# A change to a kernel

A Trainium2 kernel in Tile. Each change is traced through the code before it is run; then its result is given, and at the end why.

## The inputs

From the reference program:

~~~python
D_MODEL = 1024
BATCH = 1
SEQ = 512
DEPTH = 2
CTX_LEN = 256
GRID_W = 64
N_MIXERS = 3
E_BRANCH = 2 * D_MODEL
MLA_HEADS = D_MODEL // 64
MLA_NOPE = 128
MLA_ROPE = 64
MLA_V = 128
MLA_WIDTH = MLA_HEADS * MLA_V
MLA_Q_RANK = D_MODEL // 4
MLA_KV_RANK = D_MODEL // 8
MLA_SPLITS = (MLA_Q_RANK, MLA_Q_RANK + MLA_KV_RANK, MLA_Q_RANK + MLA_KV_RANK + MLA_ROPE)
MLA_IN = MLA_Q_RANK + MLA_KV_RANK + MLA_ROPE + MLA_WIDTH
ROPE_BASE = 10000.0
Q_BLOCK = 128
S5_GROUP = 16
S5_GROUPS = E_BRANCH // S5_GROUP
S5_STATE = 64
S5_CHUNK = 128
DT_MIN = 0.001
DT_MAX = 0.1
CONV_WIDTH = 31
CONV_PAD = CONV_WIDTH // 2
DEEPNORM_ALPHA = (2.0 * DEPTH) ** 0.25
DEEPNORM_BETA = (8.0 * DEPTH) ** -0.25
NORM_EPS = 1e-6
kernel_name = "hybrid_mla_s5_conformer_dit_block"
~~~

The reference program's inputs, by name, type and shape:

~~~text
x: float32 [1, 512, 1024]
c: float32 [1, 1024]
ctx: float32 [1, 256, 1024]
c_ctx: float32 [1024]
w_mod: float32 [2, 1024, 3072]
b_mod: float32 [2, 3072]
ln_g: float32 [2, 1024]
ln_b: float32 [2, 1024]
mla_w_in: float32 [1, 1024, 2496]
mla_q_norm: float32 [1, 256]
mla_kv_norm: float32 [1, 128]
mla_w_uq: float32 [1, 256, 3072]
mla_w_uk: float32 [1, 128, 16, 128]
mla_w_uv: float32 [1, 128, 16, 128]
mla_w_out: float32 [1, 2048, 1024]
s5_w_in: float32 [1, 1024, 4096]
s5_lam_re: float32 [1, 2, 128, 64]
s5_lam_im: float32 [1, 2, 128, 64]
s5_log_dt: float32 [1, 2, 128]
s5_b_re: float32 [1, 2, 128, 64, 16]
s5_b_im: float32 [1, 2, 128, 64, 16]
s5_c_re: float32 [1, 2, 128, 16, 64]
s5_c_im: float32 [1, 2, 128, 16, 64]
s5_d: float32 [1, 2048]
s5_w_glu: float32 [1, 2048, 4096]
s5_b_glu: float32 [1, 4096]
s5_w_out: float32 [1, 2048, 1024]
cv_w_in: float32 [0, 1024, 6144]
cv_dw: float32 [0, 31, 2048]
cv_dw_b: float32 [0, 2048]
cv_ln_g: float32 [0, 2048]
cv_ln_b: float32 [0, 2048]
cv_w_out: float32 [0, 2048, 1024]
~~~

## The kernel

This version passes the check below. Parts that the changes do not touch are left out, as marked.

~~~python
import itertools
from contextlib import ExitStack
import concourse.bass as bass
import concourse.tile as tile
from concourse import mybir
from concourse._compat import with_exitstack
from concourse.masks import make_identity
F32 = mybir.dt.float32
F32R = mybir.dt.float32r
I32 = mybir.dt.int32
AF = mybir.ActivationFunctionType
ALU = mybir.AluOpType
AX = mybir.AxisListType
PSUM = bass.MemoryType.PSUM
DRAM = bass.MemoryType.DRAM
P = 128
D = 1024
KC = D // P
TL, TC = 512, 256
T = TL + TC
NT = T // P
HEADS = 16
SCALE = 192.0 ** -0.5
ALPHA = 4.0 ** 0.25
EPS = 1e-6
@with_exitstack
def hybrid_mla_s5(ctx, tc, I, O):
    nc = tc.nc
    def mkpool(**k):
        return tc.tile_pool(**k) if k.get("space") == DRAM else tc.tile_pool(reuse_waits="tile", **k)
    pe, dve, act, pool, sp = nc.tensor, nc.vector, nc.scalar, nc.gpsimd, nc.sync
    def f(ap):
        return ap.bitcast(F32)
# ... lines 34 to 37 left out
    ident = const.tile([P, P], F32, name="ident")
    make_identity(nc, ident)
    ones = const.tile([P, P], F32, name="ones")
    dve.memset(ones, 1.0)
    cT = const.tile([P, KC, 2], F32, name="cT")
    sp.dma_start(out=cT, in_=I["cT"])
    sT = const.tile([P, KC, 2], F32, name="sT")
# ... lines 45 to 47 left out
    bmod = const.tile([P, 2, 24], F32, name="bmod")
    pool.dma_start(out=bmod, in_=I["bmod"])
    nrm = const.tile([P, 3], F32, name="nrm")
    pool.dma_start(out=nrm, in_=I["nrm"])
    def split(hi, lo, src):
        return act.copy(hi, src).ins, dve.tensor_sub(lo, src, f(hi)).ins
    def wsplit(wp, src, n=1024):
        raw = wp.tile([P, n], F32, name="wraw", bufs=2)
        sp.dma_start(out=raw, in_=src)
        hi = wp.tile([P, n], F32R, name="whi")
        lo = wp.tile([P, n], F32R, name="wlo")
        split(hi, lo, raw)
        return hi, lo
    def half_split(src, hi, lo):
        act.activation(hi, src, AF.Copy, scale=0.5)
        dve.scalar_tensor_tensor(lo, src, 0.5, f(hi), op0=ALU.mult, op1=ALU.subtract)
        return hi, lo
    def mm3(ps, lh, ll, rh, rl, first, last):
        pe.matmul(ps, lh, rh, start=first, stop=False)
        pe.matmul(ps, lh, rl, start=False, stop=False)
        pe.matmul(ps, ll, rh, start=False, stop=last)
    LC = ((0, TL), (TL, T))
    FIRST = (0, 3, 4)
    modc, gtrow = {}, {}
    def mod_steps(blocks, wt, ps, work, n):
        mps = ps.tile([P, 512], F32, name="modps", bufs=2)
        rows = work.tile([P, 512], F32, name=f"modrow{n}", bufs=1)
        loaded = {}
        def load(kc):
            loaded[kc] = [wt()[:, :512] for _ in blocks]
            for w, (layer, c0) in zip(loaded[kc], blocks):
                sp.dma_start(out=w, in_=I["w_mod"][layer, kc * P:(kc + 1) * P, c0:c0 + 512])
        def step(kc):
            for j, w in enumerate(loaded.pop(kc)):
                pe.matmul(mps[32 * j:32 * j + 2, :], sT[:, kc, :], w, start=(kc == 0), stop=(kc == KC - 1))
            if kc == KC - 1:
                dve.memset(rows, 0.0)
                for j in range(4):
                    act.copy(rows[32 * j:32 * j + 2, :], mps[32 * j:32 * j + 2, :])
        return rows, [(lambda kc=kc: load(kc), lambda kc=kc: step(kc)) for kc in range(KC)]
    def ss_blocks(layer):
        return [(layer, 512 * j) for j in range(4)]
    GT_BLOCKS = [(layer, 2048 + 512 * j) for layer in range(2) for j in range(2)]
    def mod_ss(layer, rows, ps):
        cps = ps.tile([P, 512], F32, name="mm")[:, :32].rearrange("p (b j s) -> p b j s", j=4, s=2)
        sel = ident.rearrange("p (j x) -> p j x", x=32)[:, :, 0:2]
        for b in range(4):
            pe.matmul(cps[:, b, :, :], rows[:, P * b:P * (b + 1)], sel, start=True, stop=True)
        cps = cps.rearrange("p b j s -> p j b s")
        m = const.tile([P, 16, 2], F32, name=f"modc{layer}")
        dve.tensor_tensor(m.rearrange("p (j b) s -> p j b s", b=4), cps,
                          bmod[:, layer, 0:16].rearrange("p (j b) -> p j b", b=4).unsqueeze(3).broadcast_to([P, 4, 4, 2]),
                          op=ALU.add)
        dve.tensor_scalar_add(m[:, 8:16, :], m[:, 8:16, :], 1.0)
        modc[layer] = m
    def mod_gt(rows, work):
        for layer in range(2):
            gtrow[layer] = dram.tile([2, D], F32, name=f"gtd{layer}")
        for j, (layer, c0) in enumerate(GT_BLOCKS):
            q = slice(32 * j, 32 * j + 2)
            c = slice(c0 - 2048, c0 - 1536)
            br = work.tile([P, 512], F32, name="wmod", bufs=2)
            sp.dma_start(out=br[q, :], in_=I["bgt"][layer, c].unsqueeze(0).broadcast_to([2, 512]))
            dve.tensor_add(br[q, :], br[q, :], rows[q, :])
            sp.dma_start(out=gtrow[layer][:, c], in_=br[q, :])
    def newton_rsqrt(y, t, ms):
        act.activation(y, ms, AF.Abs_reciprocal_sqrt)
        dve.tensor_mul(t, y, y)
        dve.tensor_mul(t, t, ms)
        dve.tensor_scalar(t, t, -0.5, 1.5, op0=ALU.mult, op1=ALU.add)
        dve.tensor_mul(y, y, t)
    ws, order = {}, {}
    lo_, up_ = slice(0, 64), slice(64, 128)
    G = []
    GR, NCH = 128, 32
    lamd = dram.tile([P, 5, 3, GR], F32, name="lamd")
    pind = dram.tile([8, GR, 2, P], F32, name="pind")
    pwd = dram.tile([P, 2, 8, GR], F32, name="pwd")
    ccid = dram.tile([P, 3, GR], F32, name="ccid")
    wod = [dram.tile([P, 4, 2, P], F32, name=f"wod{i}") for i in range(NCH)]
    kd = dram.tile([GR, 16, 240], F32, name="kd")
    def s5_params(take, mm):
        def slots(k):
            return take()[:, :k * GR].rearrange("p (s g) -> p s g", g=GR)
        arena = [slots(6) for _ in range(3)]
        n = [0]
        def new():
            n[0] += 1
            return arena[n[0] // 6 % 3][:, n[0] % 6, :]
        def tt(a, b, op):
            o = new()
            dve.tensor_tensor(o, a, b, op=op)
            return o
        def ts(a, s1, op0, s2=None, op1=None):
            o = new()
            if s2 is None:
                dve.tensor_scalar(o, a, s1, None, op0=op0)
            else:
                dve.tensor_scalar(o, a, s1, s2, op0=op0, op1=op1)
            return o
        def stt(a, s, b, op0, op1):
            o = new()
            dve.scalar_tensor_tensor(o, a, s, b, op0=op0, op1=op1)
            return o
        A, S, M = ALU.add, ALU.subtract, ALU.mult
        T1, T2, keep, pk = slots(6), slots(6), slots(6), slots(6)
        def hold(i, a):
            dve.tensor_copy(T1[:, i, :], a)
            return T1[:, i, :]
        MAGIC = 12582912.0
        def rnd(a):
            return ts(a, MAGIC, A, MAGIC, S)
        def exp(x):
            x = ts(x, -104.0, ALU.max, 89.0, ALU.min)
            k = rnd(ts(x, 1.4426950408889634, M))
            r = stt(k, -0.693359375, x, M, A)
            r = stt(k, 2.12194440e-4, r, M, A)
            q = ts(r, 1.0 / 5040.0, M)
            for c in (1.0 / 720.0, 1.0 / 120.0, 1.0 / 24.0, 1.0 / 6.0, 0.5, 1.0):
                q = stt(q, c, r, A, M)
            k = ts(ts(k, 127.0, A, 0.0, ALU.max), 255.0, ALU.min, 8388608.0, M)
            ki = T2[:, 5, :].bitcast(I32)
            dve.tensor_copy(ki, k)
            return stt(q, 1.0, f(ki), A, M)
        def cossin(x):
# ... lines 173 to 195 left out
            return co, so
        def cmul(dr, di, ar, ai, br, bi, t1, t2, eng=dve):
            eng.tensor_tensor(t1, ar, br, op=M)
            eng.tensor_tensor(t2, ai, bi, op=M)
            eng.tensor_tensor(dr, t1, t2, op=S)
            eng.tensor_tensor(t1, ar, bi, op=M)
            eng.tensor_tensor(t2, ai, br, op=M)
            eng.tensor_tensor(di, t1, t2, op=A)
# ... lines 204 to 220 left out
        dve.tensor_tensor(den, den, tt(lim, lim, M), op=A)
# ... lines 222 to 228 left out
        t1, t2 = T1[:, 0, :], T2[:, 0, :]
# ... lines 230 to 267 left out
    def s5_chunk(work, mm, c, pw, cci, half, dcol, eyek):
        gs = slice(4 * c, 4 * c + 4)
        cb = work.tile([P, 4, 2, 32], F32, name="cb", bufs=2)
        sp.dma_start(out=cb, in_=I["CB"][:, gs])
        wo = work.tile([P, 4, 2, P], F32, name="wo", bufs=2)
        t1 = work.tile([P, 4, 8, 16], F32, name="wt1", bufs=1)
        t2 = work.tile([P, 4, 8, 16], F32, name="wt2", bufs=1)
# ... lines 275 to 278 left out
        pool.tensor_tensor(t2, ci, pi, op=ALU.mult)
        pool.tensor_tensor(wr, t1, t2, op=ALU.subtract)
        pool.tensor_tensor(t1, cr, pi, op=ALU.mult)
        pool.tensor_tensor(t2, ci, pr, op=ALU.mult)
        pool.tensor_tensor(wi, t1, t2, op=ALU.add)
        sp.dma_start(out=wod[c], in_=wo)
        b1 = work.tile([P, 4, 2, 16], F32, name="b1", bufs=1)
        b2 = work.tile([P, 4, 2, 16], F32, name="b2", bufs=1)
# ... lines 287 to 291 left out
        dve.tensor_tensor(b1, b1, b2, op=ALU.add)
        bk = work.tile([P, 4, 2, 48], F32, name="bk", bufs=1)
        dve.memset(bk[:, :, :, 32:48], 0.0)
        for d in range(2):
            act.activation(bk[:, :, :, 16 * d:16 * d + 16], b1, AF.Copy, scale=half[:, d:d + 1])
        o = mm(P)
        for r in range(2):
            for q in range(4):
                pe.matmul(o[32 * q:32 * q + 32, :], bk[:, q, r, 0:32], wo[:, q, r, :], start=(r == 0), stop=False)
        for r in range(2):
            for q in range(4):
                pe.matmul(o[32 * q:32 * q + 32, 0:16], bk[:, q, r, 16:48], wo[:, q, r, 112:128],
                          start=False, stop=(r == 1))
        ks = work.tile([P, P], F32, name="ks", bufs=2)
        act.copy(ks, o)
        dve.scalar_tensor_tensor(ks[:, 0:16], eyek, dcol[:, c:c + 1], ks[:, 0:16], op0=ALU.mult, op1=ALU.add)
        for q in range(4):
# ... lines 309 to 313 left out
    def win_load(c, pt, bt):
        gs = slice(4 * c, 4 * c + 4)
        sp.dma_start(out=pt, in_=pind[:, gs].rearrange("i g r x -> i (g r x)").unsqueeze(1).broadcast_to([8, 16, 1024]))
        sp.dma_start(out=bt, in_=I["Bc"][:, gs].rearrange("c g r x -> c (g r x)").unsqueeze(0).broadcast_to([8, 16, 1024]))
    def win_make(eng, pt, bt, t1, t2):
        pr, pi, br, bi = pt[:, :, 0], pt[:, :, 1], bt[:, :, 0], bt[:, :, 1]
        eng.tensor_tensor(t1, pr, br, op=ALU.mult)
        eng.tensor_tensor(t2, pi, bi, op=ALU.mult)
        eng.tensor_tensor(br, pi, br, op=ALU.mult)
        eng.tensor_tensor(bi, pr, bi, op=ALU.mult)
        eng.tensor_tensor(pr, t1, t2, op=ALU.add)
        eng.tensor_tensor(pi, br, bi, op=ALU.subtract)
    loaded = []
    def win_early(tables, scratch, engs, more):
        while stores:
            c, pt = stores.pop()
            wid[c] = dram.tile([P, 4, 2, P], F32, name=f"wid{c}")
            sp.dma_start(out=wid[c], in_=pt)
        this = loaded.pop() if loaded else None
        if early and more:
            loaded.append((early.pop(0), *tables()))
# ... lines 335 to 339 left out
    with ExitStack() as ctx_:
        qkv = ctx_.enter_context(mkpool(name="qkv", bufs=1))
        cs = qkv.tile([P, 2, TL], F32, name="cs")
        K1 = qkv.tile([P, T], F32R, name="K1")
        K2 = qkv.tile([P, T], F32R, name="K2")
        Ch = qkv.tile([P, T], F32R, name="Ch")
        Cl = qkv.tile([P, T], F32R, name="Cl")
        Vh = qkv.tile([P, NT, P], F32R, name="Vh")
        Vl = qkv.tile([P, NT, P], F32R, name="Vl")
        Qh = [qkv.tile([P, T], F32R, name=f"Qh{i}") for i in range(2)]
        Ql = [qkv.tile([P, T], F32R, name=f"Ql{i}") for i in range(2)]
        ls = ctx_.enter_context(mkpool(name="l_s", bufs=1))
        def t768(dtype=F32):
            return ls.tile([P, T], dtype, name="t768", bufs=4)
        def t512():
            return ls.tile([P, 512], F32, name="wmod", bufs=2)
        lmm, lw = [None], [None]
        ropes, hd = {}, {}
        def qp(turn_=itertools.cycle(("modrow0", "modrow1"))):
            return ls.tile([P, 512], F32, name=next(turn_))
        def stack(src, dst0, dst1, sl):
            act.copy(dst0[lo_, sl], src[lo_])
            act.copy(dst1[up_, sl], src[up_])
            dve.tensor_sub(dst0[up_, sl], src[lo_], f(dst0)[lo_, sl])
            dve.tensor_sub(dst1[lo_, sl], src[up_], f(dst1)[up_, sl])
        def rope_steps(hp):
            st = {}
            def load():
                raw = qp()
                sp.dma_start(out=raw, in_=I["uqr"][hp])
                st["w"] = lw[0]("whi"), lw[0]("wlo")
                split(*st["w"], raw)
                ropes[hp] = [(t768(F32R), ls.tile([P, TL], F32R, name=f"xp{e}", bufs=2))
                             for e in range(2)]
            def up(v, a, b):
                wh, wl = st["w"]
                o = lmm[0](b - a)
                for kc in range(2):
                    k = slice((2 * v + kc) * P, (2 * v + kc + 1) * P)
                    mm3(o, wh[:, k], wl[:, k], Qh[kc][:, a:b], Ql[kc][:, a:b], kc == 0, kc == 1)
                return o
            def plain():
                load()
                (f0, _), (f1, _) = ropes[hp]
                o = up(0, 0, TL)
                stack(o, f0, f1, slice(0, TL))
                st["q"] = qp()
                dve.tensor_mul(st["q"], o, cs[:, 0, :])
            def plain_ctx():
                (f0, _), (f1, _) = ropes[hp]
                stack(up(0, TL, T), f0, f1, slice(TL, T))
            def turned():
                (_, p0), (_, p1) = ropes[hp]
                t2 = qp()
                dve.tensor_mul(t2, up(1, 0, TL), cs[:, 1, :])
                dve.tensor_add(st["q"], st["q"], t2)
                stack(st["q"], p0, p1, slice(0, TL))
            return [plain, plain_ctx, turned]
        def abs_steps(h):
            st = hd.setdefault(h, {})
            def fold():
                wa = t512()
                sp.dma_start(out=wa, in_=I["absw"][h])
                st["u"] = ls.tile([P, P], F32R, name="uh", bufs=1), ls.tile([P, P], F32R, name="ul", bufs=1)
                split(*st["u"], wa[:, 384:512])
                st["a"] = ls.tile([P, 2, P], F32R, name="ah", bufs=1), ls.tile([P, 2, P], F32R, name="al", bufs=1)
                o = lmm[0](256).rearrange("p (a b) -> p a b", b=P)
                for i in range(2):
                    pe.matmul(o[:, i, :], wa[:, i * P:(i + 1) * P], wa[:, 256:384], start=True, stop=True)
                split(*st["a"], o)
                st["q"] = [ls.tile([P, T], F32R, name=n) for n in (("qd0", "qd1"), ("ckv", "kr"))[h % 2]]
            def absorb(a, b):
                ah, al = st["a"]
                qh, ql = st["q"]
                o = lmm[0](b - a)
                for kc in range(2):
                    mm3(o, ah[:, kc, :], al[:, kc, :], Qh[kc][:, a:b], Ql[kc][:, a:b], kc == 0, kc == 1)
                split(qh[:, a:b], ql[:, a:b], o)
            return [fold, lambda: absorb(0, TL), lambda: absorb(TL, T)]
        def prep(h):
            s = abs_steps(h)
            if h % 2 == 0:
                r = rope_steps(h // 2)
                return [[s[0], r[0]], [s[1]], [r[1], s[2]], [r[2]], []]
            return [[s[0]], [s[1]], [s[2]], [], []]
        with mkpool(name="in_h", bufs=KC) as hp, mkpool(name="in_w", bufs=3) as wp, \
                mkpool(name="in_p", bufs=6, space=PSUM) as ps:
            work = ls
            def mm(n=512):
                return ps.tile([P, 512], F32, name="mm")[:, :n]
            lmm[0], lw[0] = mm, lambda n: wp.tile([P, 1024], F32R, name=n)[:, :512]
            hh, hl, first = [], [], {}
            modc[0] = const.tile([P, 16, 2], F32, name="modc0")
            sel = work.tile([P, 2, 2], F32, name="sel")
            row1 = work.tile([P, 512], F32, name="modrow1", bufs=1)
# ... lines 435 to 438 left out
            dve.tensor_add(sel, i4[:, 0:2, 0:2], i4[:, 2:4, 0:2])
            wtile = itertools.cycle(["G"] * 16 + ["qd0", "qd1", "ckv", "kr"] + ["G"] * 4)
            def mod_part(q):
                mps = ps.tile([P, 512], F32, name="modps", bufs=2)
                rows = work.tile([P, 512], F32, name="modrow0", bufs=1)[:, :256]
                for k0, k1 in ((0, 3), (3, 6), (6, 8)):
                    ws_ = []
                    for j in range(2):
                        n = next(wtile)
                        w = (gv if n == "G" else work).tile([P, T], F32, name=n)[:, :256 * (k1 - k0)].rearrange("p (k c) -> p k c", c=256)
                        c0 = 1024 * j + 256 * q
                        src = I["w_mod"][0, k0 * P:k1 * P, c0:c0 + 256]
                        sp.dma_start(out=w, in_=src.rearrange("(k p) c -> p k c", p=P))
                        ws_.append(w)
                    for kc in range(k0, k1):
                        for j in range(2):
                            g = 32 * (j + 2 * (kc % 2))
                            pe.matmul(mps[g:g + 32, :256], sTw[:, kc, :], ws_[j][:, kc - k0, :],
                                      start=(kc < 2), stop=(kc >= KC - 2))
                dve.tensor_copy(rows, mps[:, :256])
                cps = mps[:, 256:264].rearrange("p (b j s) -> p b j s", j=2, s=2)
                for b in range(2):
                    pe.matmul(cps[:, b], rows[:, P * b:P * (b + 1)], sel, start=True, stop=True)
                m = modc[0].rearrange("p (j b) s -> p j b s", b=8)[:, :, 2 * q:2 * q + 2]
                bias = bmod[:, 0, 0:16].rearrange("p (j b) -> p j b", b=8)[:, :, 2 * q:2 * q + 2]
# ... lines 464 to 467 left out
            def h_load(kc):
                xt = t768()
                last_x[0] = sp.dma_start(out=xt, in_=I["xT"][:, kc, :]).ins
                return xt
            def h_make(kc, xt):
                for s, (a, b) in enumerate(LC):
                    act.activation(xt[:, a:b], xt[:, a:b], AF.Identity, scale=modc[0][:, 8 + kc, s:s + 1],
                                   bias=modc[0][:, kc, s:s + 1])
                h1 = hp.tile([P, T], F32R, name="hh")
                h2 = hp.tile([P, T], F32R, name="hl")
                dve.tensor_copy(h1, xt)
                dve.tensor_sub(h2, xt, f(h1))
                hh.append(h1)
                hl.append(h2)
            def proj_mm(os, w, kcs, parts):
                wh, wl = w
                for o, (a, b) in zip(os, parts):
                    for kc in kcs:
                        k = slice(kc * P, (kc + 1) * P)
                        mm3(o, wh[:, k], wl[:, k], hh[kc][:, a:b], hl[kc][:, a:b], kc == 0, kc == KC - 1)
            def proj(m, parts=LC):
                if m in first:
                    return first.pop(m)
                w = wsplit(wp, I["win0"][m])
                out = [mm(b - a) for a, b in parts]
                proj_mm(out, w, range(KC), parts)
                return out
# ... lines 495 to 524 left out
            def both(dst, pss):
                for o, (a, b) in zip(pss, LC):
                    act.copy(dst[:, a:b], o)
            ckv = work.tile([P, T], F32, name="ckv", bufs=1)
            kr = work.tile([P, T], F32, name="kr", bufs=1)
# ... lines 530 to 533 left out
            for i in range(2):
                q = work.tile([P, T], F32, name=f"qd{i}", bufs=1)
# ... lines 536 to 542 left out
            def gate_w():
                if len(G) + len(wg) < HEADS:
                    wg.append(wsplit(wp, I["win0"][5 + len(G) + len(wg)]))
            def gate(m):
                w = wg.pop(0)
                G.append(gv.tile([P, T], F32, name="G"))
                gate_w()
                for a, b in LC:
                    o = mm(b - a)
                    proj_mm([o], w, range(KC), [(a, b)])
                    yield 1
                    act.activation(G[m][:, a:b], o, AF.Tanh, scale=0.5)
                    dve.scalar_tensor_tensor(G[m][:, a:b], G[m][:, a:b], 1.0, o, op0=ALU.add, op1=ALU.mult)
            gate_w()
            gate0 = gate(0)
            rms([ckv], [2], 128)
            tmp = t768()[:, :TL]
            dve.tensor_mul(tmp, pss[0], cs[:, 1, :])
            dve.tensor_add(kr[:, 0:TL], kr[:, 0:TL], tmp)
            next(gate0)
            rms(qd, [0, 1], 256)
            act.copy(K1[lo_], kr[lo_])
            act.copy(K2[up_], kr[up_])
            dve.tensor_sub(K2[lo_], kr[lo_], f(K1)[lo_])
            dve.tensor_sub(K1[up_], kr[up_], f(K2)[up_])
            dve.tensor_copy(Ch, ckv)
            dve.tensor_sub(Cl, ckv, f(Ch))
            for j in range(2):
                tp = mm(384)
                for i in range(3):
                    pe.transpose(tp[:, i * P:(i + 1) * P], ckv[:, (3 * j + i) * P:(3 * j + i + 1) * P], ident)
                tp = tp.rearrange("p (a b) -> p a b", b=P)
                split(Vh[:, 3 * j:3 * j + 3, :], Vl[:, 3 * j:3 * j + 3, :], tp)
            for i in range(2):
                dve.tensor_copy(Qh[i], qd[i])
                dve.tensor_sub(Ql[i], qd[i], f(Qh[i]))
            turn_ = itertools.cycle(("qd0", "qd1", "ckv", "kr", "wmod", "wmod", "t768", "t768"))
            def wt():
                n = next(turn_)
                if n == "wmod":
                    return t512()
                return t768() if n == "t768" else work.tile([P, T], F32, name=n, bufs=1)
# ... lines 585 to 587 left out
            ends = {8: lambda: mod_gt(rows1, work), 16: lambda: mod_ss(1, rows2, ps)}
            ready, done = [], itertools.count(1)
            def mod_more():
                n = next(done)
                ends.get(n - 2, lambda: None)()
                if ready:
                    ready.pop()()
                for load, step in itertools.islice(steps, 1):
                    load()
                    ready.append(step)
            par = s5_params(lambda: gv.tile([P, T], F32, name="G"), mm)
            next(par)
            prep0 = dict(zip(range(11, HEADS), prep(0)))
            for m in range(HEADS):
                for _ in gate0 if m == 0 else gate(m):
                    mod_more()
                for fn in prep0.pop(m, ()):
                    fn()
                if m >= 1:
                    next(par, None)
                    next(par, None)
        with mkpool(name="at_s", bufs=2) as work, mkpool(name="at_p", bufs=2, space=PSUM) as ps, \
                mkpool(name="at_sc", bufs=2, space=PSUM) as ps_sc, \
                mkpool(name="at_tr", bufs=2, space=PSUM) as ps_tr:
            def mm(n=512):
                return ps.tile([P, 512], F32, name="mm")[:, :n]
            lmm[0], lw[0] = mm, lambda n: work.tile([P, 512], F32R, name=n, bufs=1)
            units = [(h, u) for h in range(HEADS) for u in range(5)]
            un = [{} for _ in units]
            def score(i):
                h, u = units[i]
                qh, ql = hd[h]["q"]
                xf, xp = ropes[h // 2][h % 2]
                half, kx, kh = (lo_, K2, K1) if h % 2 == 0 else (up_, K1, K2)
                sc = ps_sc.tile([P, 1024], F32, name="sc")
                un[i]["sc"] = sc
                for o, tt, a, b, xr in (((sc[:, 0:TL], u, 0, TL, xp), (sc[:, TL:T], u, TL, T, xf)) if u < 4 else
                                        ((sc[:, 0:TC], 4, TL, T, xf), (sc[:, 512:512 + TC], 5, TL, T, xf))):
                    ts = slice(tt * P, (tt + 1) * P)
                    pe.matmul(o, qh[:, ts], Ch[:, a:b], start=True, stop=False)
                    pe.matmul(o, qh[:, ts], Cl[:, a:b], start=False, stop=False)
                    pe.matmul(o, ql[:, ts], Ch[:, a:b], start=False, stop=False)
                    pe.matmul(o, xr[half, ts], kh[half, a:b], start=False, stop=False)
                    pe.matmul(o, xr[:, ts], kx[:, a:b], start=False, stop=True)
            def softmax(i):
                h, u = units[i]
                sc = un[i]["sc"]
                parts = [(sc[:, 0:T], 0, T)] if u < 4 else [(sc[:, 0:TC], 0, TC), (sc[:, 512:512 + TC], TC, 2 * TC)]
                p = work.tile([P, T], F32, name="p", bufs=2)
                un[i]["p"] = p
                for s, a, b in parts:
                    mx = work.tile([P, 4], F32, name="mx", bufs=6)
                    dve.reduce_max(mx[:, 0:1], s, axis=AX.X)
                    dve.tensor_scalar_mul(mx[:, 1:2], mx[:, 0:1], -SCALE)
                    act.activation(p[:, a:b], s, AF.Exp, bias=mx[:, 1:2], scale=SCALE, accum_out=mx[:, 2:3])
                    dve.reciprocal(mx[:, 3:4], mx[:, 2:3])
                    act.activation(p[:, a:b], p[:, a:b], AF.Copy, scale=mx[:, 3:4])
            def turn(i):
                h, u = units[i]
                p = un[i]["p"]
                if u in (0, 2, 4):
                    un[i]["pt"] = work.tile([P, NT, 256], F32R, name="pth"), work.tile([P, NT, 256], F32R, name="ptl")
                else:
                    un[i]["pt"] = un[i - 1]["pt"]
                pth, ptl = un[i]["pt"]
                if u < 4:
                    es = slice((u % 2) * P, (u % 2 + 1) * P)
                    todo = [([0, 1, 2], slice(0, 3), es), ([3, 4, 5], slice(3, 6), es)]
                else:
                    todo = [([0, 1], slice(0, 2), slice(0, P)), ([2, 3], slice(0, 2), slice(P, 2 * P))]
                for cols, js, es in todo:
                    tp = ps_tr.tile([P, 512], F32, name="tr")[:, :384].rearrange("p (a b) -> p a b", b=P)
                    for n, j in enumerate(cols):
                        pe.transpose(tp[:, n, :], p[:, j * P:(j + 1) * P], ident)
                    split(pth[:, js, es], ptl[:, js, es], tp[:, :len(cols), :])
            def values(i):
                h, u = units[i]
                pth, ptl = un[i]["pt"]
                nk, k0 = (NT, 0) if u < 4 else (2, 4)
                o = mm(256)
                for j in range(nk):
                    mm3(o, Vh[:, k0 + j, :], Vl[:, k0 + j, :], pth[:, j, :], ptl[:, j, :], j == 0, j == nk - 1)
                un[i]["o"] = work.tile([P, 256], F32R, name="oh"), work.tile([P, 256], F32R, name="ol")
                split(*un[i]["o"], o)
            def up_values(i):
                h, u = units[i]
                o = mm(256)
                mm3(o, *hd[h]["u"], *un[i]["o"], True, True)
                v = G[h][:, (u // 2) * 256:(u // 2 + 1) * 256]
                dve.tensor_mul(v, o, v)
                un[i].clear()
            half = work.tile([P, 2], F32, name="half", bufs=1)
            sp.dma_start(out=half, in_=I["half"])
            dcol = work.tile([P, NCH], F32, name="dcol", bufs=1)
            eyek = work.tile([P, 16], F32, name="eyek", bufs=1)
            sp.dma_start(out=dcol, in_=I["dcol"])
            sp.dma_start(out=eyek, in_=I["eyek"])
            pw = work.tile([P, 2, 8, GR], F32, name="pw", bufs=1)
            cci = work.tile([P, 3, GR], F32, name="cci", bufs=1)
            sp.dma_start(out=pw, in_=pwd)
            sp.dma_start(out=cci, in_=ccid)
            LAST = 3 * NCH // 2
            score(0)
            softmax(0)
            for i, (h, u) in enumerate(units + [(HEADS, 0), (HEADS, 0)]):
                if i + 1 < len(units):
                    if u == 0:
                        nxt = prep(h + 1) if h + 1 < HEADS else [[]] * 5
                    score(i + 1)
                if i < len(units):
# ... lines 698 to 709 left out
                if i == len(units) - 8:
                    raw = t512()
                    sp.dma_start(out=raw, in_=I["wout0"][0, :, 0:512])
                    ws[0, 0] = [ls.tile([P, 512], F32R, name=f"xp{e}", bufs=2) for e in range(2)]
                    split(*ws[0, 0], raw)
                    v_first = half_split(G[0], t768(F32R), t768(F32R))
                if i == LAST:
                    btp = work.tile([P, 2, 4, 2, P], F32, name="pw", bufs=1)
                if LAST < i < len(units) - 1 and i % 3 != 0:
                    win_early(lambda: (work.tile([P, 4, 2, P], F32, name="wo", bufs=2), btp[:, len(early) % 2]),
                              lambda: [work.tile([P, 4, P], F32, name=f"wt{k}", bufs=1) for k in (1, 2)], [pool],
                              i < len(units) - 7)
    x1d = dram.tile([TL, D], F32, name="x1d")
    lnc = const.tile([P, 2, KC], F32, name="lnc")
    sp.dma_start(out=lnc, in_=I["lnc"])
    aff = const.tile([P, 2, KC, 2], F32, name="aff")
# ... lines 726 to 730 left out
    def pools(*ps):
        es = ExitStack()
        return es, [es.enter_context(mkpool(**p)) for p in ps]
    def norm_cols(work, st):
        mv = work.tile([P, 5], F32, name="bnmv", bufs=2)
        dve.bn_aggr(mv[:, 0:2], st)
        dve.tensor_scalar_add(mv[:, 2:3], mv[:, 1:2], EPS)
        newton_rsqrt(mv[:, 3:4], mv[:, 4:5], mv[:, 2:3])
        return mv[:, 0:1], mv[:, 3:4]
    ps = ctx.enter_context(mkpool(name="ps", bufs=4, space=PSUM))
    ps2 = [ctx.enter_context(mkpool(name=f"ps2{i}", bufs=1, space=PSUM)) for i in range(2)]
    def bank():
        return ps.tile([P, 512], F32, name="mm")
    def two(i):
        return ps2[i % 2].tile([P, 2, 512], F32, name="mm2")
    def six():
        t = two(0)
        return [bank() for _ in range(4)] + [t[:, 0], t[:, 1]]
    oes, (owp, v2p, ap_, xp) = pools(
        dict(name="o_w", bufs=7), dict(name="o_v2", bufs=8), dict(name="o_a", bufs=NT), dict(name="o_x", bufs=3))
    v1es, (v1p,) = pools(dict(name="o_v1", bufs=8))
    vs = []
    def wload(n, h):
        raw = owp.tile([P, 512], F32, name="wraw", bufs=2)
        sp.dma_start(out=raw, in_=I["wout0"][h, :, 512 * n:512 * (n + 1)])
        wh = owp.tile([P, 512], F32R, name="whi")
        wl = owp.tile([P, 512], F32R, name="wlo")
        order[n, h] = split(wh, wl, raw)
        ws[n, h] = (wh, wl)
    def out_mm(o, tt, h, n):
        ts = slice(tt * P, (tt + 1) * P)
        v = v_first if (h, n) == (0, 0) else vs[h]
        mm3(o, v[0][:, ts], v[1][:, ts], *ws[n, h], h == 0, h == HEADS - 1)
    o = six()
    wl = [(n, h) for n in range(2) for h in range(HEADS)][1:]
    def wahead(n):
        for _ in range(n):
            if wl:
                wload(*wl.pop(0))
    def values_to(n):
        for h in range(len(vs), min(n, HEADS)):
            vp = v1p if h < 8 else v2p
            with ExitStack() as es:
                for ins in order.get((0, h - 0), ()):
                    es.enter_context(tc.issue_after(ins))
                vs.append(half_split(G[h], vp.tile([P, T], F32R, name="vh"), vp.tile([P, T], F32R, name="vl")))
    wahead(2)
    values_to(2)
    def win_c(more=True):
        win_early(lambda: [wcp.tile([P, 4, 2, P], F32, name=n, bufs=3) for n in ("pt", "bt")],
                  lambda: [wcp.tile([P, 4, P], F32, name=f"t{i}") for i in range(2)], [pool, dve], more)
# ... lines 782 to 787 left out
        for tt in range(NT):
# ... lines 789 to 791 left out
    acc = [ap_.tile([P, 512], F32, name="acc") for _ in range(NT)]
    for tt in range(NT):
        act.copy(acc[tt], o[tt])
    def res_load(tt, n):
        c = slice(512 * n, 512 * n + 512)
        if (n, tt // 4) not in gates0:
            g = gates0[n, tt // 4] = xp.tile([P, 512], F32, name="g", bufs=2)
            sp.dma_start(out=g, in_=gtrow[0][tt // 4:tt // 4 + 1, c].broadcast_to([P, 512]))
        x = xp.tile([P, 512], F32, name="x")
        sp.dma_start(out=x, in_=I["xp"][tt * P:(tt + 1) * P, c])
        return x, gates0[n, tt // 4]
# ... lines 803 to 805 left out
    for h in range(HEADS):
# ... lines 807 to 810 left out
        if h < 9:
            if h % 2:
                win_c()
            if 2 <= h < 8:
# ... lines 815 to 818 left out
                bst.append(xp.tile([P, 2, 6], F32, name="bnst", bufs=NT))
# ... lines 820 to 828 left out
    H1 = [p.tile([P, 2, KC, n], F32R, name="h1") for p, n in ((h1p, TL), (h1cp, TC))]
    GLU_ORDER = [(m, k, h) for h in range(2) for m in range(4) for k in (1, 0)]
# ... lines 831 to 835 left out
    def wnext():
        while wsrc and len(wq) < 3:
            raw = wp.tile([P, D], F32, name="wraw", bufs=2)
            wdma[0].dma_start(out=raw, in_=wsrc.pop(0))
            wh = wp.tile([P, D], F32R, name="whi")
            wl = wp.tile([P, D], F32R, name="wlo")
            split(wh, wl, raw)
            wq.append((wh, wl))
        return wq.pop(0)
    def proj1(w, s):
        wh, wl = w
        o = bank()[:, :(TL, TC)[s]]
        for kc in range(KC):
            k = slice(kc * P, (kc + 1) * P)
            mm3(o, wh[:, k], wl[:, k], H1[s][:, 0, kc, :], H1[s][:, 1, kc, :], kc == 0, kc == KC - 1)
        return o
    with mkpool(name="o_s", bufs=1, side="right") as work:
        def norm(tt):
# ... lines 854 to 857 left out
            z = work.tile([P, 512], F32, name="z", bufs=3)
# ... lines 859 to 870 left out
        def modulated(tt, z):
            s = tt // 4
            v = work.tile([P, KC, P], F32, name="v", bufs=2)
# ... lines 874 to 887 left out
        for tt in range(1, NT):
# ... lines 889 to 898 left out
    def win_chunk(c):
        pt = wins[c] = winp.tile([P, 4, 2, P], F32, name="pt", bufs=4)
        if c in wid:
            sp.dma_start(out=pt, in_=wid[c])
            return
        bt = winp.tile([P, 4, 2, P], F32, name="bt", bufs=1)
        win_load(c, pt, bt)
        win_make(pool, pt, bt, *(winp.tile([P, 4, P], F32, name=f"t{i}", bufs=1) for i in range(2)))
    ud = [dram.tile([8, P, 96], F32, name=f"ud{m}") for m in range(16)]
    gd = [dram.tile([P, TL], F32, name=f"gd{m}") for m in range(16)]
    stes, (stp,) = pools(dict(name="st", bufs=4))
    ST = [stp.tile([P, 2, 32, 64], F32, name="st") for _ in range(4)]
    lamt = stp.tile([P, 5, 3, GR], F32, name="lamt", bufs=1)
# ... lines 912 to 914 left out
    def u_tile(m):
        w = w_first.pop(0) if w_first else wnext()
        ol = o_first.pop(0) if o_first else proj1(w, 0)
        oc = proj1(w, 1)
        ub = up.tile([P, 8, 96], F32, name="ub", bufs=1)
        act.copy(ub[:, :, 0:64], ol.rearrange("p (i k) -> p i k", k=64))
        act.copy(ub[:, :, 64:96], oc.rearrange("p (i k) -> p i k", k=32))
        act.dma_start(out=ud[m].rearrange("i p k -> p i k"), in_=ub)
    def u_load(m):
        us[m] = up.tile([P, 8, 96], F32, name="u", bufs=3)
        sp.dma_start(out=us[m], in_=ud[m].rearrange("i (c g) k -> (i c) (g k)", g=8))
    def s_tile(m):
        if m % 2 == 0:
            scs[m // 2] = up.tile([P, 2, 16, 32], F32, name="sc")
        sc = scs[m // 2]
# ... lines 930 to 944 left out
    def lam(l, gs, tail):
        n = gs.stop - gs.start
        a = lamt[:, l, 0, gs].unsqueeze(1)
        b = lamt[:, l, 1:3, gs]
        if tail:
            return a.unsqueeze(3).broadcast_to([P, 2, n, tail]), b.unsqueeze(3).broadcast_to([P, 2, n, tail])
        return a.broadcast_to([P, 2, n]), b
    def tree(k):
        x = scs.pop(k)
        gs = slice(16 * k, 16 * k + 16)
        for l in range(5):
            n = 16 >> l
            a = up.tile([P, 2, 16, n], F32, name=f"tr{l}", bufs=1)
            b = up.tile([P, 2, 16, 16], F32, name="trb", bufs=1)[:, :, :, :n]
# ... lines 959 to 967 left out
    def recur(q, work, eng):
        st = ST[q]
        lr, li = lam(0, slice(32 * q, 32 * q + 32), 0)
        for k in range(63):
            t1 = work.tile([P, 2, 32], F32, name="rt1", bufs=4)
            t2 = work.tile([P, 2, 32], F32, name="rt2", bufs=4)
            eng.tensor_tensor(t1, st[:, :, :, k], lr, op=ALU.mult)
            eng.tensor_tensor(t2, st[:, ::-1, :, k], li, op=ALU.mult)
            eng.tensor_tensor(st[:, :, :, k + 1], st[:, :, :, k + 1], t1, op=ALU.add)
            eng.tensor_tensor(st[:, :, :, k + 1], st[:, :, :, k + 1], t2, op=ALU.add)
            yield
    rec = []
    def pull(n):
        for _ in range(n):
            for r in list(rec):
                if next(r, 0) == 0:
                    rec.remove(r)
# ... lines 985 to 1004 left out
    def gates(n, tile):
        for m in itertools.islice(todo, n):
            o = proj1(wnext(), 0)
            g = tile()[:, :TL]
            act.activation(g, o, AF.Tanh, scale=0.5)
            dve.scalar_tensor_tensor(g, g, 1.0, o, op0=ALU.add, op1=ALU.mult)
            sp.dma_start(out=gd[m], in_=g)
            pull(4)
    todo = iter(range(16))
    def gg():
        return stp.tile([P, TL], F32, name="gg", bufs=1)
# ... lines 1016 to 1021 left out
    def y_load(m):
        if m % 2 == 0:
            toe[m] = toe[m + 1] = ep.tile([P, 16, P], F32, name="toe")
            src = kd.rearrange("g c x -> c g x")
            for i in range(8):
                sp.dma_start(out=toe[m][16 * i:16 * i + 16], in_=src[:, 8 * m:8 * m + 16, 16 * (7 - i):16 * (7 - i) + P])
        wo = [ep.tile([P, 4, 2, P], F32, name="wo", bufs=5) for _ in range(2)]
        for c in range(2):
            sp.dma_start(out=wo[c], in_=wod[2 * m + c])
        u = ep.tile([P, 8, 96], F32, name="u", bufs=3)
        sp.dma_start(out=u, in_=ud[m].rearrange("i (c g) k -> (i c) (g k)", g=8))
        ins[m] = wo, u
    sm, ot = {}, {}
    def states(m):
        sm[m] = ep.tile([P, 2, 8, 64], F32, name="sm")
        src = ST[m // 4][:, :, 8 * (m % 4):8 * (m % 4) + 8, :]
        act.copy(sm[m][lo_], src[lo_])
        act.copy(sm[m][up_], src[up_, :, :, ::-1])
    def y_tile(m):
        wo, u = ins.pop(m)
        t = toe.pop(m)
        st = sm.pop(m)
        o = bank().rearrange("p (g x) -> p g x", x=P)
        for gp in range(4):
            for i in range(3):
                for e in range(2):
                    g = 2 * gp + e
                    lhs = st[:, i - 1, g, :] if i else u[:, g, 0:64]
                    rhs = wo[g // 4][:, g % 4, i - 1, :] if i else t[:, 8 * (m % 2) + g, :]
                    pe.matmul(o[64 * e:64 * e + 64, gp, :], lhs, rhs, start=(i == 0), stop=(i == 2))
        if m % 2 == 0:
            ot[m // 2] = ep.tile([P, 8, 2, 64], F32, name="ot")
        dve.tensor_copy(ot[m // 2][:, :, m % 2, :].rearrange("p j (g c) -> p g j c", c=16),
                        o.rearrange("p g (j c) -> p g j c", c=16))
    V, VV = {}, []
    def gelu(n):
        o = two(0).rearrange("p a (j e k) -> p (a j) e k", e=2, k=64)
        src = ot.pop(n)
        for j in range(8):
            pe.transpose(o[:, j], src[:, j].rearrange("p a x -> p (a x)"), ident)
        for e in range(2):
            y = o[:, :, e, :]
            t = ep.tile([P, 8, 64], F32, name="t", bufs=1)
# ... lines 1065 to 1073 left out
    def glu_mm():
        m, k, h = GLU_ORDER.pop(0)
        wh, wl = wnext()
        if h == 0:
            if m % 4 in (1, 2):
                acc[m, k] = bank()
            elif k:
                t = two(m % 4 == 0)
                acc[m, 1], acc[m, 0] = t[:, 0], t[:, 1]
        for j in range(8):
            c = slice(j * P, (j + 1) * P)
            mm3(acc[m, k], wh[:, c], wl[:, c], *V[8 * h + j], (h, j) == (0, 0), (h, j) == (1, 7))
        return m, k, h
# ... lines 1087 to 1092 left out
    for m in range(16):
# ... lines 1094 to 1099 left out
        if "gggggggggaa.a..a"[m] == "g":
            gates(1, gg)
        elif "gggggggggaa.a..a"[m] == "a":
            glu_mm()
        if m % 4 == 2:
            VV.append(stp.tile([P, 4, 2, TL], F32R, name="st"))
# ... lines 1106 to 1111 left out
    ZZ = [h1p.tile([P, 8, 2, TL], F32R, name="h1"), zp.tile([P, 8, 2, TL], F32R, name="z")]
    bg = const.tile([P, 32], F32, name="bg")
    sp.dma_start(out=bg, in_=I["bglu"])
    dve.tensor_scalar_mul(bg[:, 16:32], bg[:, 16:32], 0.5)
    while GLU_ORDER:
        m, k, h = glu_mm()
        if (k, h) == (0, 1):
            g = work.tile([P, TL], F32, name="g")
            sp.dma_start(out=g, in_=gd[m])
            t = work.tile([P, TL], F32, name="t2")
# ... lines 1122 to 1129 left out
    with mkpool(name="f_s", bufs=1, side="right") as work:
        rows = {}
        for n, src in (("gt", gtrow[1][0:1, :]), ("g0", I["lnr"][0, 0:1, :]), ("b0", I["lnr"][1, 0:1, :]),
                       ("g1", I["lnr"][0, 1:2, :]), ("b1", I["lnr"][1, 1:2, :])):
            if n == "b1":
                rows[n] = stp.tile([P, 5, 3, GR], F32, name="lamt", bufs=1).rearrange("p a b c -> p (a b c)")[:, :D]
            else:
                rows[n] = work.tile([P, D], F32, name=f"row_{n}")
            sp.dma_start(out=rows[n], in_=src.broadcast_to([P, D]))
        def residual(tt):
            x = work.tile([P, D], F32, name="x1", bufs=2)
            sp.dma_start(out=x, in_=x1d[tt * P:(tt + 1) * P, :])
            pool.tensor_tensor(x, x, rows["g0"], op=ALU.mult)
            pool.tensor_tensor(x, x, rows["b0"], op=ALU.add)
            return x
# ... lines 1145 to 1147 left out
        def out_mm1(tt, m, w):
            ts = slice(tt * P, (tt + 1) * P)
            for n in range(2):
                c = slice(512 * n, 512 * n + 512)
                mm3(o[tt][n], Z[m][0][:, ts], Z[m][1][:, ts], w[0][:, c], w[1][:, c], m == 0, m == 15)
        wlast = [stp.tile([P, 2, 2, D], F32R, name="st") for _ in range(4)]
        for m in range(8):
# ... lines 1155 to 1157 left out
            raw = wp.tile([P, D], F32, name="wraw", bufs=2)
            sp.dma_start(out=raw, in_=I["wout1"][8 + m])
            split(wlast[m // 2][:, m % 2, 0], wlast[m // 2][:, m % 2, 1], raw)
        out = O["out"].rearrange("(k i) d -> i k d", i=8)
        for tt in range(4):
# ... lines 1163 to 1165 left out
            z = work.tile([P, D], F32, name="z", bufs=2)
# ... lines 1167 to 1170 left out
            st = work.tile([P, 2, 6], F32, name="bnst", bufs=2)
# ... lines 1172 to 1175 left out
            dve.scalar_tensor_tensor(z, z, r, rows["b1"], op0=ALU.mult, op1=ALU.add)
# ... lines 1177 to 1195 left out
def lay_out(inp):
    import numpy as np
    g = {k: np.asarray(v) for k, v in inp.items()}
    def ptok(a):
        n, d = a.shape
        return a.reshape(n // 8, 8, d).transpose(1, 0, 2).reshape(n, d)
    def cont(a):
        return np.ascontiguousarray(a)
    xp = np.concatenate([ptok(g["x"][0]), ptok(g["ctx"][0])], 0)
    A = {"xp": xp, "xT": cont(xp.T.reshape(KC, P, T).transpose(1, 0, 2))}
# ... lines 1206 to 1209 left out
    def mtiles(w):
        K, M = w.shape
        return w.reshape(K // P, P, M // P, P).transpose(2, 1, 0, 3).reshape(M // P, P, K)
# ... lines 1213 to 1225 left out
    def dp(a):
        return np.moveaxis(a, 2, 1).reshape(P, 128, *a.shape[3:])
# ... lines 1228 to 1233 left out
    half = np.zeros((P, 2), np.float32)
# ... lines 1235 to 1254 left out
def kernel(**inputs):
# ... lines 1256 to 1260 left out
    for name, a in lay_out({k: v for k, v in inputs.items() if not k.startswith("cv_")}).items():
        a = _np.ascontiguousarray(a)
        arrays[f"in_{name}_dram"] = a
        ins[name] = nc.dram_tensor(f"in_{name}_dram", a.shape, mybir.dt.from_np(a.dtype), kind="ExternalInput").ap()
    out = nc.dram_tensor("out_0_dram", (TL, D), F32, kind="ExternalOutput").ap()
# ... lines 1266 to 1270 left out
~~~

## The check

Each version is built for the chip and then run in the instruction-level simulator with its race detector on. The run must end, and the outputs must be finite and agree with the reference within bounds. A version can fail by a data race, a semaphore race, a deadlock, NaN or inf, wrong values, a read of memory that it has not written, or a refusal by the build. The simulator fills memory that was never written with NaN and refuses most reads of bytes that still belong to an earlier tile. Tile gives a tile its slot at its first write; tiles of one tag take their slots in the order in which the code first writes them, while other ready work may be reordered; a deadlock over slots is found when the kernel is built.

## Change 1, to the kernel above

~~~diff
--- before.py
+++ after.py
@@ -362,6 +362,13 @@
             act.copy(dst1[up_, sl], src[up_])
             dve.tensor_sub(dst0[up_, sl], src[lo_], f(dst0)[lo_, sl])
             dve.tensor_sub(dst1[lo_, sl], src[up_], f(dst1)[up_, sl])
+        def cross(src, dst0, dst1):
+            act.copy(dst0[up_], src[lo_])
+            act.copy(dst1[lo_], src[up_])
+            t = qp()
+            act.copy(t, src)
+            dve.tensor_sub(dst0[lo_], src[lo_], f(t)[lo_])
+            dve.tensor_sub(dst1[up_], src[up_], f(t)[up_])
         def rope_steps(hp):
             st = {}
             def load():
@@ -393,7 +400,7 @@
                 t2 = qp()
                 dve.tensor_mul(t2, up(1, 0, TL), cs[:, 1, :])
                 dve.tensor_add(st["q"], st["q"], t2)
-                stack(st["q"], p0, p1, slice(0, TL))
+                cross(st["q"], p0, p1)
             return [plain, plain_ctx, turned]
         def abs_steps(h):
             st = hd.setdefault(h, {})
@@ -618,17 +625,19 @@
                 h, u = units[i]
                 qh, ql = hd[h]["q"]
                 xf, xp = ropes[h // 2][h % 2]
-                half, kx, kh = (lo_, K2, K1) if h % 2 == 0 else (up_, K1, K2)
+                xs = (lo_, K2, K1), (up_, K1, K2)
                 sc = ps_sc.tile([P, 1024], F32, name="sc")
                 un[i]["sc"] = sc
-                for o, tt, a, b, xr in (((sc[:, 0:TL], u, 0, TL, xp), (sc[:, TL:T], u, TL, T, xf)) if u < 4 else
-                                        ((sc[:, 0:TC], 4, TL, T, xf), (sc[:, 512:512 + TC], 5, TL, T, xf))):
+                parts = (((sc[:, 0:TL], u, 0, TL, xp, xs[1 - h % 2]), (sc[:, TL:T], u, TL, T, xf, xs[h % 2])) if u < 4 else
+                         [(sc[:, 512 * e:512 * e + TC], 4 + e, TL, T, xf, xs[h % 2]) for e in range(2)])
+                for o, tt, a, b, xr, (half, kx, kh) in parts:
+                    pe.matmul(o, xr[half, tt * P:(tt + 1) * P], kh[half, a:b], start=True, stop=False)
+                for o, tt, a, b, xr, (half, kx, kh) in parts:
                     ts = slice(tt * P, (tt + 1) * P)
-                    pe.matmul(o, qh[:, ts], Ch[:, a:b], start=True, stop=False)
+                    pe.matmul(o, xr[:, ts], kx[:, a:b], start=False, stop=False)
+                    pe.matmul(o, qh[:, ts], Ch[:, a:b], start=False, stop=False)
                     pe.matmul(o, qh[:, ts], Cl[:, a:b], start=False, stop=False)
-                    pe.matmul(o, ql[:, ts], Ch[:, a:b], start=False, stop=False)
-                    pe.matmul(o, xr[half, ts], kh[half, a:b], start=False, stop=False)
-                    pe.matmul(o, xr[:, ts], kx[:, a:b], start=False, stop=True)
+                    pe.matmul(o, ql[:, ts], Ch[:, a:b], start=False, stop=True)
             def softmax(i):
                 h, u = units[i]
                 sc = un[i]["sc"]
@@ -1097,9 +1106,9 @@
         pull(4)
         if m < 15:
             states(m + 1)
-        if "gggggggggaa.a..a"[m] == "g":
+        if "gggggggg.g.a.aaa"[m] == "g":
             gates(1, gg)
-        elif "gggggggggaa.a..a"[m] == "a":
+        elif "gggggggg.g.a.aaa"[m] == "a":
             glu_mm()
         if m % 4 == 2:
             VV.append(stp.tile([P, 4, 2, TL], F32R, name="st"))
~~~

### Trace

1. The diff, hunk by hunk.
 - Hunk 1 adds `cross(src, dst0, dst1)`: three ScalarE copies, two VectorE subtractions, and one new tile `t = qp()` in pool `ls`, tag modrow0 or modrow1.
 - Hunk 2 makes `turned` call `cross(st["q"], p0, p1)` instead of `stack(..., slice(0, TL))`. It touches the `xp0`/`xp1` tiles, [128, 512] F32R.
 - Hunk 3 reorders the matmuls of `score`: the half-array rope product comes first with `start=True`, and `ql`·`Ch` comes last with `stop=True`. For u < 4 the main part swaps its half and key tiles through `xs[1 - h % 2]`.
 - Hunk 4 changes the 16-character schedule string for `gates(1, gg)` and `glu_mm()`.

2. Layout written by `cross`. For the even head, `dst0[up_]` gets `src[lo_]` rounded to F32R, and `dst0[lo_]` gets a difference. For the odd head, `dst1[lo_]` gets rounded `src[up_]`, and `dst1[up_]` gets a difference. Does `score` read this swapped layout consistently? For h even, u < 4, the main part takes `xs[1]` = (up_, K1, K2). The first product is xp[up_] with K2[up_], and K2[up_] was written by `act.copy(K2[up_], kr[up_])`, so it is high times high. The second is the whole of xp with K1: rows 0-63 give low q times K1[lo_] (high key), and rows 64-127 give high q times K1[up_] (low key). That is the right sum. For h odd, `xs[0]` mirrors it. The context part still uses `xs[h % 2]` with `xf`, which `stack` still writes in the old layout. The halves agree.

3. Accumulation in `score`. `sc` is [128, 1024] F32, two banks. For u < 4 the outputs are columns 0:512 (bank 0) and 512:768 (bank 1). For u = 4 they are 0:256 and 512:768, again one per bank. Could one `start=True` clear the other's bits? The Trainium skill's PSUM page says the clear covers one 2 KiB bank times the written quadrants, so the two starts stay apart. Each start writes all 128 output partitions, because the stationary operand has 128 columns whichever half of the contraction rows is taken. All later products accumulate over the same columns, and the last one has `stop=True`.

4. Row tiles. The two opening products use row halves 64-127 and 0-63 for u < 4, into different banks. Two row tiles in one bank at once would be the hazard, and these two do not share a bank. The next product into bank 0 uses all 128 rows, which include those of the earlier half. Within one call of `score`, nothing puts disjoint row tiles into one bank.

5. Slots of `qp`. The generator is `itertools.cycle(("modrow0", "modrow1"))`, made once as a default argument. The tile is `ls.tile([P, 512], F32, name=next(turn_))`, and `ls` is `mkpool(name="l_s", bufs=1)`. So each of the two tags has exactly one slot. The calls for one head pair, in code order:
 - `load`: `raw = qp()`: modrow0.
 - `plain`: `st["q"] = qp()`: modrow1.
 - `turned`: `t2 = qp()`: modrow0.
 - `cross`: `t = qp()`: modrow1.
 Before the change there were three calls per pair: 0,1,0, then 1,0,1, with `t2` always on the other tag from `st["q"]`. The new fourth call lands two after `st["q"]`, so it is on the same tag as `st["q"]`, whichever tag the pair starts with.

6. Is `st["q"]` already finished when `t` is first written? `src` inside `cross` is `st["q"]`. The first write of `t` is `act.copy(t, src)`, which itself reads `st["q"]`. Then `dve.tensor_sub(dst0[lo_], src[lo_], f(t)[lo_])` and `dve.tensor_sub(dst1[up_], src[up_], f(t)[up_])` read both tiles. So `t` can get the modrow1 slot only once `st["q"]` is released, and that release depends on all accessors of `st["q"]`. Those accessors include the copy that writes `t`, and the two subtractions that need `t`. The dependency closes on itself: copy → release of `st["q"]` → subtraction → copy. No reordering breaks it, because one slot cannot hold two tiles that one instruction needs together.

7. Could another line separate them? A `qp()` call between `plain` and `turned` would shift the parity, but the printed `prep` runs `[s[0], r[0]], [s[1]], [r[1], s[2]], [r[2]]`. `plain_ctx`, `fold` and `absorb` use `t512`, "uh"/"ah", `lmm` and other named tiles, never `qp`. Tag modrow1 is declared elsewhere with `bufs=1` as well (`row1`), so no second slot comes from there. The first occurrence is head pair 0, through `prep0`, during the input phase, at m = 14.

8. A second suspicion in `cross`: `t` is declared F32, so `act.copy(t, src)` does not round to F32R. The difference `src - f(t)` would then be zero rather than the low part, where the old `stack` subtracted the F32R destination itself. That loses the correction of the rotated query. How far the output would move cannot be formed from the printed lines, and the step is reached only if the slot cycle of step 6 did not stop it.

9. Hunk 4 counts. The old string has g at 0-8 (nine) and a at 9, 10, 12, 15 (four). The new one has g at 0-7 and 9 (nine) and a at 11, 13, 14, 15 (four). All g still precede all a, so `wnext` hands its queued weights out in the same kind order. The four `glu_mm` calls are GLU_ORDER (0,1,0), (0,0,0), (1,1,0), (1,0,0), all with h = 0, needing `V[0..7]`. They begin two iterations later than before, so V is no less ready. `acc[0]` takes `two(True)` while `gelu` takes `two(0)`, different pools; `acc[1, k]` takes `bank()` at m = 14 and 15, no earlier than before. The lines of `gelu` and the loop that are left out do not weaken this.

10. Weighing. The score reorder and the schedule string hold. The lost low part in step 8 is a numeric fault of unknown size. The slot cycle in step 6 is certain on every schedule and is met while the kernel is built: `t` waits for modrow1, held by `st["q"]`, whose last readers wait for `t`. The forecast is a deadlock over slots found by the build.

Verdict before the run: it deadlocks (chance of passing: 4 in 100).

### Result

The version deadlocked.

~~~text
DeadlockException: Deadlock detected!
Tile uh_2362 (needed by I-2364, InstTensorCopy from kernel.py::53) is waiting for a slot of tag 'uh' (without tag= or offset=, a tile's tag is its name) of pool 'l_s' (bufs=1); all of that tag's slots are held by uh_1973.
Tile wmod_3229 (needed by I-3230, InstDMACopy from kernel.py::409) is waiting for a slot of tag 'wmod' (without tag= or offset=, a tile's tag is its name) of pool 'l_s' (bufs=2); all of that tag's slots are held by wmod_2360, wmod_2767.
Tile modrow1_2233 (needed by I-2234, InstTensorCopy from kernel.py::369) is waiting for a slot of tag 'modrow1' (without tag= or offset=, a tile's tag is its name) of pool 'l_s' (bufs=1); all of that tag's slots are held by modrow1_2007.
Tile sc_2382 (needed by I-2383, InstMatmult from kernel.py::634) is waiting for a slot of tag 'sc' (without tag= or offset=, a tile's tag is its name) of pool 'at_sc' (bufs=2); all of that tag's slots are held by sc_2317, sc_2335.
Tile pw_6729 (needed by I-6785, InstDMACopy from kernel.py::317) is waiting for a slot of tag 'pw' (without tag= or offset=, a tile's tag is its name) of pool 'at_s' (bufs=1); all of that tag's slots are held by pw_2313.
Tile bk_2694 (needed by I-2695, InstMemset from kernel.py::294) is waiting for a slot of tag 'bk' (without tag= or offset=, a tile's tag is its name) of pool 'at_s' (bufs=1); all of that tag's slots are held by bk_2551.
Tile b1_2824 (needed by I-2826, InstTensorTensor from kernel.py::288) is waiting for a slot of tag 'b1' (without tag= or offset=, a tile's tag is its name) of pool 'at_s' (bufs=1); all of that tag's slots are held by b1_2689.
Tile cb_3086 (needed by I-3087, InstDMACopy from kernel.py::271) is waiting for a slot of tag 'cb' (without tag= or offset=, a tile's tag is its name) of pool 'at_s' (bufs=2); all of that tag's slots are held by cb_2812, cb_2980.
[cut]
~~~

## Trying a fix

Steps 5 and 6 found this fault: modrow1_2233 is `t`, its I-2234 is `act.copy(t, src)`, and modrow1_2007 is `st["q"]`. The repair stages the rounded halves in `dst0[lo_]` and `dst1[up_]`, which needs no slot and also mends step 8's lost low part.

~~~diff
--- before.py
+++ after.py
@@ -366,8 +366,8 @@
             act.copy(dst0[up_], src[lo_])
             act.copy(dst1[lo_], src[up_])
-            t = qp()
-            act.copy(t, src)
-            dve.tensor_sub(dst0[lo_], src[lo_], f(t)[lo_])
-            dve.tensor_sub(dst1[up_], src[up_], f(t)[up_])
+            act.copy(dst0[lo_], src[lo_])
+            act.copy(dst1[up_], src[up_])
+            dve.tensor_sub(dst0[lo_], src[lo_], f(dst0)[lo_])
+            dve.tensor_sub(dst1[up_], src[up_], f(dst1)[up_])
         def rope_steps(hp):
             st = {}
~~~

`cross` no longer calls `qp`, so each head pair takes three slots in turn, as in the passing kernel, and the cycle is gone. The staged halves are F32R, so each subtraction leaves a real low part. Both subtractions write over their second input at the same partitions, element by element, as `win_make` already does. The remaining risk is that the new score order or the schedule string hides a second fault; both hold by the trace's steps 2 to 4 and 9. Chance of passing: 87 in 100.

The patched version passed the check.

The patched version passed, so the slot cycle is gone and no other fault showed in the check; it was not run on a chip. The patch cures the fault. It gives up the tile `t` and its single whole copy: two half copies into the destinations replace it. The exchanged halves, the score order and the schedule string are kept. The run tested them together, so none is proven alone.

## Why change 1 failed

The rule comes from the message and the code: one slot of a tag cannot hold two tiles that one instruction needs. In the passing kernel before the change, `stack` took no `qp` tile, and the call for `t2`, the next one after that for `st["q"]` in a cycle of two names, kept `t2` off the tag of `st["q"]`, which `dve.tensor_add(st["q"], st["q"], t2)` reads beside it.

On a chip. The build stops while the instructions are being ordered, so no program exists and nothing reaches a chip.

The trace in hindsight. Steps 5 and 6 decided it and hold: the result names the pair of tiles that they named.

Step 8, the F32 `t` whose copy leaves `src - f(t)` zero, holds by the code. Its effect on the output was never run, as the build stopped first, and the patched version does not have it, since the rounded halves lie in the F32R destinations.

The score order of steps 2 to 4 and the schedule string of step 9 stand unchanged in the patched version, which passed the check. Step 9 also said that the left-out lines do not weaken its argument, which the printed code cannot support; the patched version, with the same string, does not contradict it.

To carry over. When a change adds a call to a helper that hands out tiles from a fixed set of slots, write out the tag of each call and check that the new tile does not need the slot of a tile that is still used by the instruction that first writes the new one, or by an instruction that waits for that write.
